# A change to a kernel

A Trainium2 kernel in raw Bass. Each change is traced through the code before it is run; then its result is given, and at the end why.

## The inputs

From the reference program:

~~~python
D_MODEL = 2048
BATCH = 1
SEQ = 512
DEPTH = 1
CHUNK = 64
Q_BLOCK = 128
N_MIXERS = 3
N_HEADS = 4
HEAD_DIM = 256
ATTN_WIDTH = N_HEADS * HEAD_DIM
DIFF_QK_DIM = HEAD_DIM // 2
D_FF = -(-8 * D_MODEL // (3 * 256)) * 256
RMS_EPS = 1e-6
DIFF_EPS = 1e-5
ALIBI_MAX_EXP = 8.0
HI = lax.Precision.HIGHEST
kernel_name = "chunk_causal_hybrid_fox_stickbreak_diffattn"
_drawn_inputs = setup_inputs
def setup_inputs(seed: int = 0) -> dict:
    key = jax.random.key(seed)
    keys = jax.random.split(key, 20)
    D, H, A = D_MODEL, N_HEADS, ATTN_WIDTH
    n_fox = len(range(0, DEPTH, N_MIXERS))
    n_sb = len(range(1, DEPTH, N_MIXERS))
    n_diff = len(range(2, DEPTH, N_MIXERS))
    def nrm(i, shape, scale):
        return jax.random.normal(keys[i], shape, jnp.float32) * scale
    return {
        "x": nrm(0, (BATCH, SEQ, D), 1.0),
        "norm_mix": 1.0 + nrm(1, (DEPTH, D), 0.02),
        "fox_w_in": nrm(2, (n_fox, D, 3 * A + H), D ** -0.5),
        "fox_b_f": 2.0 + nrm(3, (n_fox, H), 0.5),
        "fox_w_out": nrm(4, (n_fox, A, D), A ** -0.5),
        "sb_w_in": nrm(5, (n_sb, D, 3 * A), D ** -0.5),
        "sb_w_out": nrm(6, (n_sb, A, D), A ** -0.5),
        "diff_w_in": nrm(7, (n_diff, D, 3 * A), D ** -0.5),
        "diff_lambda_q1": nrm(8, (n_diff, DIFF_QK_DIM), 0.1),
        "diff_lambda_k1": nrm(9, (n_diff, DIFF_QK_DIM), 0.1),
        "diff_lambda_q2": nrm(10, (n_diff, DIFF_QK_DIM), 0.1),
        "diff_lambda_k2": nrm(11, (n_diff, DIFF_QK_DIM), 0.1),
        "diff_subln": 1.0 + nrm(12, (n_diff, HEAD_DIM), 0.02),
        "diff_w_out": nrm(13, (n_diff, A, D), A ** -0.5),
        "norm_ffn": 1.0 + nrm(14, (DEPTH, D), 0.02),
        "ffn_w_gate_up": nrm(15, (DEPTH, D, 2 * D_FF), D ** -0.5),
        "ffn_w_down": nrm(16, (DEPTH, D_FF, D), D_FF ** -0.5),
        "final_norm": 1.0 + nrm(17, (D,), 0.02),
    }
def setup_inputs(seed=0):
    import zlib
    import numpy as np
    out = dict(_drawn_inputs(seed))
    spreads = {}
    factors = {'norm_mix': 4.331, 'norm_ffn': 4.0, 'final_norm': 2.822}
    for name, (base, spread) in spreads.items():
        noise = np.random.default_rng([zlib.crc32(name.encode()), seed]).standard_normal(out[name].shape)
        drawn = base * np.exp(spread * noise) if base else spread * noise
        out[name] = __import__('jax').numpy.asarray(drawn.astype(out[name].dtype))
    for name, factor in factors.items():
        out[name] = (out[name] * factor).astype(out[name].dtype)
    return out
~~~

## The kernel

This version passes the check below. Parts that the changes do not touch are left out, as marked.

~~~python
from contextlib import ExitStack
import concourse.bass as bass
from concourse import mybir
F32 = mybir.dt.float32
F32R = mybir.dt.float32r
ALU = mybir.AluOpType
ACT = mybir.ActivationFunctionType
AX = mybir.AxisListType.X
P = 128
SLAB = 2048
RAW = 3
RING = 2
BANK = 512
RMS_EPS = 1e-6
FLT_MAX = 3.4028234e38
QK, VV = 4, 2
PER_HEAD = QK + VV
PASSES = ((0, 0), (0, 1), (1, 0))
class At:
    def __init__(self, off, per=0, i=0):
        assert per % (RAW * RING) == 0
        self.off, self.per, self.i = off, per, i
        self.raw, self.ring = off % RAW, off % RING
    def count(self, more=0):
        return self.per * self.i + (self.off + more)
    def landed(self):
        return (16 * (self.per // RAW)) * self.i + 16 * (self.off // RAW + 1)
    def plus(self, j):
        return At(self.off + j, self.per, self.i)
HALF = 256
# ... lines 31 to 44 left out
        self.first = 8 + 7 * self.nth if r is None else 7 * u
# ... lines 46 to 78 left out
    def count(self, e):
        return counted(SEVENS, SEVENS, self.r, 7 * self.j + self.step(e))
# ... lines 81 to 100 left out
def fox_layer(nc, x, norm_mix, w_in, b_f, w_out, norm_ffn, w_gu, w_down, norm_out, out):
    _, S, D = x.shape
    H = b_f.shape[1]
    A = w_out.shape[1]
    HD = A // H
    F = w_down.shape[1]
    NT, ND = S // P, D // P
# ... lines 108 to 114 stand in the diff
    SCALE = HD ** -0.5
    FIRST_WO = PER_HEAD * H
    FIRST_FFN = FIRST_WO + 2 * NC
# ... lines 118 to 127 left out
    w_in_v = w_in.rearrange("a (c p) n -> p (a c) n", p=P)
# ... lines 129 to 134 left out
    with ExitStack() as ctx:
        def sb(name, shape, dt=F32):
            return ctx.enter_context(nc.sbuf_tensor(name, shape, dt))
        def sem(name):
            return ctx.enter_context(nc.semaphore(name))
        def f32(ap):
            return ap.bitcast(F32)
# ... lines 142 to 155 left out
        hT_both = sb("hT", [P, 2, ND, S], F32R)
        split_both = sb("split", [P, 2, RING, SLAB], F32R)
        hT = [hT_both[:, part, :, :] for part in range(2)]
        split = [split_both[:, part, :, :] for part in range(2)]
        raw = sb("raw", [P, RAW, SLAB])
# ... lines 161 to 178 left out
        xres = xres_flat[:].rearrange("p (t d) -> p t d", d=D)
# ... lines 180 to 182 left out
        vT = sb("vT", [P, NH, S])
        decay_h = sb("decay_h", [P, S], F32R)
        tmp = sb("tmp", [P, 4, BANK])
# ... lines 186 to 188 left out
        wf = sb("wf", [P, ND, H])
        rows = sb("rows", [P, H, 4])
        row_of = sb("row_of", [P, 8])
        head_of = sb("head_of", [P, H])
        bf_all = sb("bf_all", [P, H])
        bf = sb("bf", [P, 1])
# ... lines 195 to 203 stand in the diff
        var = sb("var", [P, NT])
        rstd = sb("rstd", [P, NT])
        warm = f32(decay_s[:])
        ps = ctx.enter_context(nc.psum_tensor("ps", [P, 8, BANK], F32))
        PROJ = (0, 1)
        PVB = (2, 3)
        GATE = PVB[0]
# ... lines 211 to 219 stand in the diff
                                        for t in (hT_both, oT_both, split_both))
        s3_flat = s3_both[:, :].rearrange("p (n a) -> p n a", n=2)
        A11, A12, A21, A22 = (halves(hT_flat, at * SLAB) for at in range(4))
        S1, S2 = halves(oT_flat, 0), halves(oT_flat, SLAB)
        S3, S4 = halves(s3_flat, 0), halves(split_flat, SLAB)
        SEVEN = ((A11, 0), (S1, 1), (S2, 0), (A12, 3), (S3, 0), (S4, 2), (A22, 0))
# ... lines 226 to 271 left out
        DOWN_SEVEN = ((0, 0, 0, 1), (1, 1, 1, 1), (0, 0, 1, -1), (1, 0, 1, 1), (0, 1, 1, -1), (2, 0, 0, 1), (0, 1, 0, 1))
        def y_pair(dn, e):
            _, half, second, _ = DOWN_SEVEN[e]
# ... lines 275 to 278 left out
        LAST_UNIT = Unit(GROUPS - 2, G - 1)
        x_in = [sem(f"x_in{i}") for i in range(NT)]
        gain_in = sem("gain_in")
        wf_in = sem("wf_in")
        bf_in = sem("bf_in")
        raw_in = [sem(f"raw_in{i}") for i in range(RAW)]
        part_in = [sem(f"part_in{i}") for i in range(6)]
        out_done = sem("out_done")
        hi_ready = sem("hi_ready")
        lo_ready = sem("lo_ready")
        slab_used = sem("slab_used")
        const_set = sem("const_set")
        sq_done = sem("sq_done")
        stat = sem("stat")
# ... lines 293 to 300 stand in the diff
        h_turned = sem("h_turned")
        hT_hi = sem("hT_hi")
        hT_done = sem("hT_done")
        pad_hi = sem("pad_hi")
        pad_lo = sem("pad_lo")
        warmed = sem("warmed")
        f_done = sem("f_done")
        gate_v = sem("gate_v")
# ... lines 309 to 312 left out
        v_taken = sem("v_taken")
# ... lines 314 to 363 left out
        d_seeded = sem("d_seeded")
        block = ctx.enter_context(nc.Block())
        def tmp_row(tb):
# ... lines 367 to 395 stand in the diff
                eng.wait_ge(slab_used, at.per * at.i + (n + 1))
            elif n < FIRST_FFN:
                cb, second = divmod(n - FIRST_WO, 2)
                if second:
                    eng.wait_ge(y_done, NT * (cb + 1))
                else:
                    eng.wait_ge(slab_used, FIRST_WO + cb + 1)
            else:
                eng.wait_ge(slab_used, FIRST_WO + NC + (n - FIRST_FFN) + 1)
        def slab(halves, at, part, tile, cols):
            return halves[part][:, at.ring, tile * cols:(tile + 1) * cols]
        @block.sync
        def _(sp):
            def load(at, view, source, first=False):
                if not first:
                    sp.wait_ge(lo_ready, at.count(1 - RAW))
# ... lines 412 to 434 stand in the diff
                a = At(FIRST_WO + j)
                cb, kt = j // 2, (j % 2) * (NK // 2)
                load(a, tile_of(a, BANK), w_out_v[:, kt:kt + NK // 2, cb * BANK:(cb + 1) * BANK])
            for j in range(2):
                load(At(FIRST_FFN + j), tile_of(At(FIRST_FFN + j), P), w_gu_v[:, :, j * F:j * F + P])
            def load_part(r, name, i):
                n, _ = place(r, name, i)
                if name == "plain":
                    up, second, u = i % 4 >= 2, i % 2, 1 + i // 4
                else:
                    up, second, u = name in ("B12", "B22"), name in ("B21", "B22"), i
# ... lines 446 to 557 left out
            for tb in range(NT):
                for q, ready, count in ((2, out_act, 1), (0, out_act, 2), (1, out_dve, 1), (3, out_dve, 2)):
                    sp.wait_ge(ready, 2 * tb + count)
                    sp.dma_start(out_v[:, tb, q * BANK:(q + 1) * BANK], y(tb, q)).then_inc(out_done, 16)
            sp.wait_ge(out_done, 16 * NT * NC)
# ... lines 563 to 573 stand in the diff
            nc.gpsimd.affine_select(out=bound[:], in_=bound[:], compare_op=ALU.is_ge, fill=-FLT_MAX, base=0,
                                    pattern=[[-1, P]], channel_multiplier=1).then_inc(const_set, 1)
            nc.gpsimd.affine_select(out=rows[:], in_=rows[:], compare_op=ALU.not_equal, fill=1.0, base=0,
                                    pattern=[[-32, H], [-1, 4]], channel_multiplier=1).then_inc(const_set, 1)
# ... lines 578 to 583 left out
            for norm in range(2):
                for tb in range(NT):
# ... lines 586 to 589 left out
                    else:
                        pool.wait_ge(sq_done, NT + NT * NC * norm - NT + tb + 1)
                        step(nc.gpsimd.tensor_tensor(out=pairs[:], in0=sumsq[:, tb, 0:2], in1=sumsq[:, tb, 2:4],
                                                     op=ALU.add))
                        step(nc.gpsimd.tensor_tensor(out=v1, in0=pairs[:, 0:1], in1=pairs[:, 1:2], op=ALU.add))
                        total = v1
# ... lines 596 to 608 stand in the diff
                x1, x2 = (slot(place(at.r, name, at.u)[0]) for name in (into, other))
                nc.gpsimd.tensor_tensor(out=turn_of[:], in0=half[:], in1=half[:], op=ALU.add).then_inc(part_turns, 1)
                pool.dma_start(x1, x2, accum_op=ALU.add).then_inc(done, 16)
# ... lines 612 to 682 left out
                sum_of_two(tb)
            for first in (0, 2):
                mean_of_three(first)
# ... lines 686 to 692 stand in the diff
                act.wait_ge(raw_in[at.raw], at.landed())
# ... lines 694 to 712 stand in the diff
                    nc.scalar.activation(tmp_row(tb), ps[:, SC[tb], 0:(tb + 1) * P], ACT.Exp,
                                         bias=negmax[:, tb:tb + 1],
                                         accum_out=rowsum[:, tb:tb + 1]).then_inc(exp_done, 1)
# ... lines 716 to 721 left out
            def take_pT(h):
                for b in range(PT_BANKS):
                    act.wait_ge(pt_done, PT_BANKS * h + (b + 1))
                    nc.scalar.activation(pT[0][:, b * BANK:b * BANK + pt_cols[b]], ps[:, SC[b], 0:pt_cols[b]],
                                         ACT.Copy).then_inc(pt_hi, 1)
            def take_o(h):
                for d in range(NH):
# ... lines 729 to 735 stand in the diff
                fresh = before is None
                if not fresh:
                    split_hi(at.plus(1))
                    softmax(before)
# ... lines 740 to 749 left out
                take_qk(h, at, 2)
                split_hi(at.plus(4))
                if not fresh:
# ... lines 753 to 765 stand in the diff
                act.wait_ge(gate_s, 2)
                nc.scalar.activation(tmp[:, 3, :], tmp[:, 2, :], ACT.Ln, bias=1.0).then_inc(gate_s, 1)
            def square_x(tb):
                act.wait_ge(x_in[tb], 16)
                if tb >= 2:
                    act.wait_ge(sq_done, tb - 1)
# ... lines 772 to 796 stand in the diff
            with act.Fori(1, H) as h:
                head(At(0, PER_HEAD, h), h, before=h - 1)
            wo = At(FIRST_WO)
# ... lines 800 to 815 left out
            for cb in range(NC - 1):
# ... lines 817 to 820 left out
                if cb < NC - 2:
                    split_hi(wo.plus(2 * cb + 4))
            last = NC - 1
            def square_last(tb):
# ... lines 825 to 838 stand in the diff
            def scale_out(tb, cb):
                act.wait_ge(rstd_ready, NT * 2 + tb + 1)
                act.wait_ge(weighted, (0 if cb else NT) + tb + 1)
                nc.scalar.activation(y(tb, cb), y(tb, cb), ACT.Copy,
                                     scale=rstd[:, tb:tb + 1]).then_inc(out_act, 1)
# ... lines 844 to 1055 left out
        @block.vector
        def _(dve):
            def split_lo(at):
# ... lines 1059 to 1079 stand in the diff
            def softmax(h):
                for tb in range(NT):
                    dve.wait_ge(s_done, NT * h + (tb + 1))
# ... lines 1083 to 1099 left out
            def take_pT(h):
                for b in range(PT_BANKS):
                    at = slice(b * BANK, b * BANK + pt_cols[b])
                    dve.wait_ge(pt_hi, PT_BANKS * h + (b + 1))
                    nc.vector.tensor_tensor(pT[1][:, at], ps[:, SC[b], 0:pt_cols[b]], f32(pT[0][:, at]),
                                            ALU.subtract).then_inc(pt_ready, 1)
            def take_o(h):
                for d in range(NH):
# ... lines 1108 to 1114 stand in the diff
                                               ALU.mult, ALU.subtract).then_inc(qk_done, 1)
            def head(at, h, head_col, before=None):
                fresh = before is None
# ... lines 1118 to 1124 stand in the diff
                nc.vector.tensor_scalar(decay_h[:], f32(decay_s[:]), head_col, None,
# ... lines 1126 to 1155 stand in the diff
            dve.wait_ge(stat, 2)
            nc.vector.tensor_scalar(row_of[:, 6:8], row_of[:, 2:4], -1.0, None, ALU.mult).then_inc(stat, 1)
            nc.vector.tensor_tensor(row_of[:, 4:5], row_of[:, 0:1], row_of[:, 1:2], ALU.add).then_inc(stat, 1)
            nc.vector.tensor_tensor(row_of[:, 5:6], row_of[:, 2:3], row_of[:, 3:4], ALU.add).then_inc(stat, 1)
            z, soft, logs, cum, mixed = tmp[:, 0, :], tmp[:, 3, :], tmp[:, 1, :], tmp[:, 2, :], tmp[:, 3, :]
# ... lines 1161 to 1165 left out
            def gate_sums():
                def by_part(t):
                    return t.rearrange("p (n t) -> p n t", n=2)
                dve.wait_ge(f_done, 1)
                nc.vector.tensor_copy(by_part(logs), ps[:, GATE:GATE + 2, HALF:S]).then_inc(gate_v, 1)
                dve.wait_ge(gate_v, 1)
                nc.vector.tensor_tensor(by_part(cum), ps[:, GATE:GATE + 2, 0:HALF], by_part(logs),
                                        ALU.add).then_inc(gate_v, 1)
# ... lines 1174 to 1205 stand in the diff
            wo = At(FIRST_WO)
            split_lo(wo.plus(1))
            softmax(H - 1)
# ... lines 1209 to 1211 left out
            def add(count, cb, bank, tb):
# ... lines 1213 to 1216 left out
            for cb in range(NC - 1):
# ... lines 1218 to 1221 left out
                if cb < NC - 2:
                    split_lo(wo.plus(2 * cb + 4))
            cb = NC - 1
            dve.wait_ge(x_in[cb], 32)
# ... lines 1226 to 1244 stand in the diff
                for cb in (1, 3):
                    nc.vector.scalar_tensor_tensor(y(tb, cb), y(tb, cb), rstd[:, tb:tb + 1],
                                                   gain_out[:, cb * BANK:(cb + 1) * BANK],
                                                   ALU.mult, ALU.mult).then_inc(out_dve, 1)
# ... lines 1249 to 1455 left out
            def fourth_piece(i):
# ... lines 1457 to 1461 left out
                step(into, into, f32(S2[0][:, c]), ALU.add)
                dve.wait_ge(s_sum, 24 + 3 * i + 2)
                step(into, into, f32(S2[1][:, c]), ALU.add)
# ... lines 1465 to 1471 stand in the diff
            sum_piece(1)
            sum_piece(2)
            named_lo(None, 2, "plain", 2)
# ... lines 1475 to 1513 left out
        def _(pe):
            def products(bank, stationary, moving, tiles, first=True, last=True):
                for t in tiles:
                    for sp, mp in PASSES:
                        ins = nc.tensor.matmul(bank, stationary(sp, t), moving(mp, t),
# ... lines 1519 to 1540 stand in the diff
                pe.wait_ge(qk_done, QK * h + QK)
                for tb in range(NT):
                    t, keys = slice(tb * P, (tb + 1) * P), (tb + 1) * P
                    bank = ps[:, SC[tb], 0:keys]
# ... lines 1545 to 1548 left out
            def turn_v(h):
                pe.wait_ge(v_taken, VV * h + VV)
                for b in range(2):
                    for tb in (2 * b, 2 * b + 1):
                        for d in range(NH):
                            col = (tb % 2) * HD + d * P
                            ins = nc.tensor.transpose(ps[:, PVB[b], col:col + P], vT[:, d, tb * P:(tb + 1) * P],
# ... lines 1556 to 1577 left out
            def head(at, h, before=None):
# ... lines 1579 to 1590 left out
                for j in range(3, PER_HEAD):
                    pe.wait_ge(qk_done, QK * h + (j - 1))
                    project(at.plus(j), PROJ[j % 2]).then_inc(slab_used, 1)
            def stay_warm(n, bank=PROJ[0]):
# ... lines 1595 to 1628 stand in the diff
            wo = At(FIRST_WO)
            def mix(cb, tb, tiles, first=False, last=False):
                at = wo.plus(2 * cb)
                return products(ps[:, YB[cb % 2][tb], :], lambda part, k: oT[part][:, k, tb * P:(tb + 1) * P],
                                lambda part, k: slab(split, at.plus(k // 4), part, k % 4, BANK),
                                tiles, first=first, last=last)
# ... lines 1635 to 1649 left out
            for tb in range(NT):
                ins = mix(0, tb, late, last=True)
                ins.then_inc(y_done, 1)
            def half(cb, part, tb):
# ... lines 1654 to 1656 left out
                ins = mix(cb, tb, range(4 * part, 4 * part + 4), first=part == 0, last=part == 1)
                if part == 1:
                    ins.then_inc(y_done, 1)
                elif tb == NT - 1:
                    ins.then_inc(slab_used, 1)
            for cb in range(1, NC - 1):
                for part in range(2):
                    for tb in range(NT):
# ... lines 1665 to 1676 stand in the diff
                for k in tiles:
                    for part in range(2):
                        nc.tensor.matmul(out, slab(split, at, 0, k, P), h_ffn[part][:, h, k, :],
                                         start=k == 0 and part == 0, stop=False)
                pe.wait_ge(lo_ready, at.count(1))
                for k in tiles:
                    ins = nc.tensor.matmul(out, slab(split, at, 1, k, P), h_ffn[0][:, h, k, :],
                                           start=False, stop=k == ND - 1)
                return ins
            def plain_part(n, bank, second):
# ... lines 1687 to 1692 left out
                for k in range(QK8):
                    for part in range(2):
                        ins = nc.tensor.matmul(out, ring(None, 0, n)[:, k * P:(k + 1) * P], h_ffn[part][:, :, QK8 * second + k, :],
# ... lines 1696 to 1739 left out
            def down_product(dn, e):
# ... lines 1741 to 1750 left out
                def passes(part_of_t, parts_of_s, tiles, ends):
                    for i in range(dn.pairs):
                        for tile in tiles:
                            for part in parts_of_s:
                                ins = nc.tensor.matmul(
# ... lines 1756 to 1766 left out
                        passes(1, range(1), [tile], True).then_inc(d_product, 1)
                    return
                passes(0, range(2), range(2), False).then_inc(d_highs, 1)
# ... lines 1770 to 1781 stand in the diff
                plain_part(n, GU[(n // 4 + 1) % 2][n // 2 % 2], n % 2)
            unit(Unit(None, PLAIN))
# ... lines 1784 to 1820 left out
~~~

## The check

Each version is built for the chip and then run in the instruction-level simulator with its race detector on. The run must end, and the outputs must be finite and agree with the reference within bounds. A version can fail by a data race, a semaphore race, a deadlock, NaN or inf, wrong values, a read of memory that it has not written, or a refusal by the build. The simulator fills memory that was never written with NaN and refuses most reads of bytes that still belong to an earlier tile. The race detector takes semaphore waits and drains, with what follows from them, as order. Queue order serves between TensorE's matmuls and transposes, except in the row-tile case below; on another engine it does not order a compute instruction's write after an earlier compute instruction's read, whatever the distance. It also counts as data races, when nothing orders them, two engines on one PSUM bank and 32-partition quadrant, reads included; two matmuls from different row tiles of one tiling mode into one bank and quadrant; and two Pool instructions in which different Q7 cores both read or both write the same 16 partitions, the cores being counted from each operand's start partition. A wait on an engine's compute instruction covers its earlier compute instructions. Most reads of SBUF or PSUM bytes last written under another tensor's name are refused, padding included.

## Change 1, to the kernel above

~~~diff
--- before.py
+++ after.py
@@ -108,7 +108,6 @@
     NH = HD // P
     NK = A // P
     NC = D // BANK
-    OWN = (3, 4)
     G = 4
     GROUPS = F // P // G
     FFN = 3 * G
@@ -195,9 +194,10 @@
         negmax = sb("negmax", [P, NT])
         rowsum = sb("rowsum", [P, NT])
         rinv = sb("rinv", [P, NT])
-        sb("mixer_rest", [P, 248])
+        root_row = sb("root_row", [P, S])
         ident = sb("ident", [P, P])
         half = sb("half", [P, 1])
+        gain_col = sb("gain_col", [P, ND])
         turn_of = sb("turn_of", [P, 1])
         sumsq = sb("sumsq", [P, NT, NC])
         pairs = sb("pairs", [P, 2])
@@ -211,9 +211,12 @@
         SC = (4, 5, 6, 7)
         YB = ((0, 1, 7, 4), (2, 3, 5, 6))
         GU = ((2, 3), (0, 1))
+        TURN_BANKS = ((2, 0, 3, 1, 4, 5, 6, 7), (1, 4, 5, 6, 7, 1, 4, 5))
+        FIVE = 5
         def flat(t):
             return t[:, :, :].rearrange("p a b -> p (a b)")
         h_ffn = [flat(t).rearrange("p (h k t) -> p h k t", k=ND, t=HALF) for t in hT]
+        h_both = hT_both[:, :, :, :].rearrange("p n a b -> p n (a b)").rearrange("p n (h k t) -> p n h k t", k=ND, t=HALF)
         def halves(both, at):
             return [both[:, part, at:at + SLAB] for part in range(2)] + [both[:, :, at:at + SLAB]]
         hT_flat, oT_flat, split_flat = (t[:, :, :, :].rearrange("p n a b -> p n (a b)")
@@ -293,8 +296,17 @@
         var_step = sem("var_step")
         rstd_ready = sem("rstd_ready")
         h_ready = sem("h_ready")
-        scaled = sem("scaled")
-        h_pool = sem("h_pool")
+        gain_turned = sem("gain_turned")
+        gain_taken = sem("gain_taken")
+        x_turned = sem("x_turned")
+        x_hi = sem("x_hi")
+        x_lo = sem("x_lo")
+        first_hi = sem("first_hi")
+        first_lo = sem("first_lo")
+        root_spread = sem("root_spread")
+        root_turned = sem("root_turned")
+        root_set = sem("root_set")
+        rescaled = sem("rescaled")
         weighted = sem("weighted")
         out_act = sem("out_act")
         out_dve = sem("out_dve")
@@ -367,29 +379,20 @@
             return tmp[:, :, :].rearrange("p a b -> p (a b)")[:, p_at[tb]:p_at[tb] + (tb + 1) * P]
         pad = oT[0][:, 0:4, :].rearrange("p a b -> p (a b)").rearrange("p (k n) -> p k n", n=P)
         LOW = 16
-        def own_chunks(norm, tb, q):
-            return NT * sum(OWN[:norm]) + OWN[norm] * tb + q + 1
-        def shared_chunks(norm, tb, q):
-            return NT * (norm * NC - sum(OWN[:norm])) + (NC - OWN[norm]) * tb + q - OWN[norm] + 1
-        def wait_normalised(eng, norm, tb, q):
-            if q < OWN[norm]:
-                eng.wait_ge(h_ready, own_chunks(norm, tb, q))
-            else:
-                eng.wait_ge(h_pool, shared_chunks(norm, tb, q))
         COMPLETE = [(0, 2), (1, 2), (0, 0), (1, 0), (0, 3), (0, 1), (1, 3), (1, 1)]
         def squared(q, tile):
             return NT + NT * NC + 2 * q + tile + 1
         def y(tb, cb):
             return xres[:, tb, cb * BANK:(cb + 1) * BANK]
-        def turned(norm, tb, q):
-            if norm == 0 and tb == 1:
-                return (PROJ + PVB)[q], 0
-            before = tb - 1 if norm or tb != 2 else 0
-            return (YB[0] if norm else SC)[q], NT * NC * norm + NC * before + q + 1 if tb else 0
-        def turned_to(part, norm, tb, q):
-            if norm:
-                return h_ffn[part][:, tb // 2, 4 * q:4 * q + 4, (tb % 2) * P:(tb % 2 + 1) * P]
-            return hT[part][:, 4 * q:4 * q + 4, tb * P:(tb + 1) * P]
+        def turned(tb, q):
+            return YB[0][q], NC * (tb - 1) + q + 1 if tb else 0
+        def turned_to(part, tb, q):
+            return h_ffn[part][:, tb // 2, 4 * q:4 * q + 4, (tb % 2) * P:(tb % 2 + 1) * P]
+        def chunk_of(h, c):
+            return ps[:, TURN_BANKS[h][c // 2], (c % 2) * HALF:(c % 2 + 1) * HALF]
+        gain_rows = tmp[:, 0, 0:P]
+        def piece(t, j):
+            return t[:, 0, j * BANK:(j + 1) * BANK]
         def wait_used(eng, at):
             n = at.off
             if n < FIRST_WO:
@@ -412,23 +415,24 @@
                 sp.dma_start(view, source).then_inc(raw_in[at.raw], 16)
             def tile_of(at, cols):
                 return raw[:, at.raw, :].rearrange("p (k n) -> p k n", n=cols)
-            def load_head(h):
+            def load_head(h, start=0):
                 at = At(0, PER_HEAD, h)
-                for j in range(PER_HEAD):
+                for j in range(start, PER_HEAD):
                     a = at.plus(j)
                     col = h * HD + ((j // NH) * A + (j % NH) * P)
                     load(a, tile_of(a, P), w_in_v[:, :, bass.ds(col, P)],
                          first=isinstance(h, int) and j < RAW)
-            for tb in range(NT):
+            def load_x(tb):
                 sp.dma_start(xres[:, tb, :], x_v[:, tb, :]).then_inc(x_in[tb], 16)
-                if tb == 0:
-                    sp.dma_start(gain[:], norm_mix.rearrange("a d -> (a d)").partition_broadcast(P)
-                                 ).then_inc(gain_in, 16)
-                if tb == 1:
-                    with nc.allow_non_contiguous_dma(reason="the gate's four columns"):
-                        sp.dma_start(wf[:], w_in_v[:, :, 3 * A:3 * A + H]).then_inc(wf_in, 16)
+            load_x(0)
+            load_x(1)
+            with nc.allow_non_contiguous_dma(reason="the gate's four columns"):
+                sp.dma_start(wf[:], w_in_v[:, :, 3 * A:3 * A + H]).then_inc(wf_in, 16)
+            load(At(0), tile_of(At(0), P), w_in_v[:, :, 0:P], first=True)
+            load_x(2)
+            load_x(3)
             sp.dma_start(bf_all[:], b_f.rearrange("a h -> (a h)").partition_broadcast(P)).then_inc(bf_in, 16)
-            load_head(0)
+            load_head(0, 1)
             with sp.Fori(1, H) as h:
                 load_head(h)
             for j in range(2 * NC):
@@ -563,11 +567,12 @@
         @block.gpsimd
         def _(pool):
             nc.gpsimd.memset(warm, 0.0).then_inc(const_set, 1)
+            nc.gpsimd.memset(gain_rows, 0.0).then_inc(const_set, 1)
             nc.gpsimd.memset(half[:], -0.5).then_inc(const_set, 1)
             nc.gpsimd.memset(ident[:], 0.0).then_inc(const_set, 1)
             nc.gpsimd.memset(bound[:], FLT_MAX).then_inc(const_set, 1)
             nc.gpsimd.memset(rows[:], 0.0).then_inc(const_set, 1)
-            pool.wait_ge(const_set, 5)
+            pool.wait_ge(const_set, 6)
             nc.gpsimd.affine_select(out=ident[:], in_=ident[:], compare_op=ALU.not_equal, fill=1.0, base=0,
                                     pattern=[[-1, P]], channel_multiplier=1).then_inc(const_set, 1)
             nc.gpsimd.memset(oT[0][:, 0:4, :].bitcast(F32), 0.0).then_inc(const_set, 1)
@@ -596,13 +601,6 @@
                     step(nc.gpsimd.tensor_scalar(v1, total, 1.0 / D, RMS_EPS, ALU.mult, ALU.add))
                     nc.gpsimd.tensor_tensor(out=rstd[:, tb:tb + 1], in0=v1, in1=half[:],
                                             op=ALU.pow).then_inc(rstd_ready, 1)
-                    if tb == 0:
-                        pool.wait_ge(gain_in, 16 * (norm + 1))
-                    for q in range(OWN[norm], NC):
-                        pool.wait_ge(scaled, shared_chunks(norm, tb, q))
-                        nc.gpsimd.tensor_tensor(out=tmp[:, q, :], in0=tmp[:, q, :],
-                                                in1=gain[:, q * BANK:(q + 1) * BANK],
-                                                op=ALU.mult).then_inc(h_pool, 1)
             def part_by_dma(at, j, into, other, done):
                 if at.r is not None or j:
                     pool.wait_ge(part_turns, counted(2, 8, at.r, 2 * at.nth + j))
@@ -686,7 +684,8 @@
                 mean_of_three(first + 1)
                 mean_of_four(first)
                 mean_of_four(first + 1)
-        CONSTS = 9
+        CONSTS = 10
+        IDENT = 7
         @block.scalar
         def _(act):
             def split_hi(at, first=False):
@@ -694,19 +693,17 @@
                 if not first:
                     wait_used(act, at.plus(-RING))
                 nc.scalar.activation(split[0][:, at.ring, :], raw[:, at.raw, :], ACT.Copy).then_inc(hi_ready, 1)
-            def take_hT(norm, tb, chunks=range(NC)):
-                for q in chunks:
-                    act.wait_ge(h_turned, 4 * NT * norm + 4 * tb + q + 1)
-                    nc.scalar.activation(turned_to(0, norm, tb, q),
-                                         ps[:, turned(norm, tb, q)[0], :].rearrange("p (c t) -> p c t", t=P),
+            def take_hT(tb):
+                for q in range(NC):
+                    act.wait_ge(h_turned, NC * tb + q + 1)
+                    nc.scalar.activation(turned_to(0, tb, q),
+                                         ps[:, turned(tb, q)[0], :].rearrange("p (c t) -> p c t", t=P),
                                          ACT.Copy).then_inc(hT_hi, 1)
-            def scale(norm, tb):
-                act.wait_ge(rstd_ready, NT * norm + tb + 1)
-                for q in range(OWN[norm], NC):
-                    if tb:
-                        act.wait_ge(h_turned, 4 * NT * norm + 4 * tb + q - 3)
-                    nc.scalar.activation(tmp[:, q, :], y(tb, q), ACT.Copy,
-                                         scale=rstd[:, tb:tb + 1]).then_inc(scaled, 1)
+            def take_x(h, chunks=range(ND)):
+                for c in chunks:
+                    act.wait_ge(x_turned, 8 * h + c // 2 + 1)
+                    nc.scalar.activation(h_ffn[0][:, h, c, :], chunk_of(h, c), ACT.Copy,
+                                         scale=gain_col[:, c:c + 1]).then_inc(x_hi, 1)
             def softmax(h):
                 for tb in range(NT):
                     act.wait_ge(max_ready, NT * h + (tb + 1))
@@ -729,7 +726,7 @@
                     act.wait_ge(pv_done, NH * h + (d + 1))
                     nc.scalar.activation(oT[0][:, h * NH + d, :], ps[:, PVB[d], :], ACT.Copy).then_inc(o_hi, 1)
             def take_qk(h, at, j):
-                wait_used(act, at.plus(j))
+                act.wait_ge(rescaled, QK * h + (j + 1))
                 nc.scalar.activation(qk[j // NH][0][:, j % NH, :], ps[:, PROJ[j % 2], :], ACT.Copy,
                                      scale=SCALE if j < NH else 1.0).then_inc(qk_hi, 1)
             def head(at, h, before=None):
@@ -753,13 +750,9 @@
                     take_o(before)
                 take_qk(h, at, 3)
                 split_hi(at.plus(5))
-                for j in range(VV):
-                    wait_used(act, at.plus(QK + j))
-                    nc.scalar.activation(vT[:, j, :], ps[:, PROJ[j % 2], :], ACT.Copy).then_inc(v_taken, 1)
-                    if j == 0:
-                        split_hi(at.plus(6))
+                split_hi(at.plus(6))
             def gate_softplus():
-                act.wait_ge(gate_v, 4)
+                act.wait_ge(gate_v, 5)
                 nc.scalar.activation(tmp[:, 1, :], tmp[:, 0, :], ACT.Abs).then_inc(gate_s, 1)
                 act.wait_ge(gate_s, 1)
                 nc.scalar.activation(tmp[:, 2, :], tmp[:, 1, :], ACT.Exp, scale=-1.0).then_inc(gate_s, 1)
@@ -772,25 +765,27 @@
                 nc.scalar.activation(oT[1][:, NC * (tb % 2):NC * (tb % 2) + NC, :],
                                      xres[:, tb, :].rearrange("p (c n) -> p c n", n=BANK),
                                      ACT.Square, accum_out=sumsq[:, tb, 0:1]).then_inc(sq_done, 1)
+            act.wait_ge(const_set, 2)
+            act.dma_start(gain_rows[0:ND, :], norm_mix.rearrange("a (c p) -> (a c) p", p=P)).then_inc(gain_in, 16)
+            act.wait_ge(gain_turned, 1)
+            nc.scalar.activation(gain_col[:], ps[:, TURN_BANKS[0][0], 0:ND], ACT.Copy).then_inc(gain_taken, 1)
             square_x(0)
-            scale(0, 0)
-            take_hT(0, 0, range(0, NC // 2))
-            square_x(1)
-            take_hT(0, 0, range(NC // 2, NC))
+            act.wait_ge(gain_taken, 1)
+            take_x(0, range(0, 4))
             act.wait_ge(wf_in, 16)
             act.wait_ge(const_set, CONSTS)
             for r in range(4):
                 nc.scalar.activation(pad[:, :, r::32], wf[:], ACT.Copy).then_inc(pad_hi, 1)
-            scale(0, 1)
-            take_hT(0, 1)
+            take_x(0, range(4, ND))
+            act.wait_ge(raw_in[0], 16)
+            for j in range(4):
+                nc.scalar.activation(piece(split[0], j), piece(raw, j),
+                                     ACT.Copy).then_inc(first_hi if j < 3 else hi_ready, 1)
+            take_x(1)
+            split_hi(At(1), first=True)
+            square_x(1)
             square_x(2)
             square_x(3)
-            scale(0, 2)
-            split_hi(At(0), first=True)
-            take_hT(0, 2)
-            scale(0, 3)
-            take_hT(0, 3)
-            split_hi(At(1), first=True)
             act.wait_ge(gate_v, 2)
             act.dma_start(tmp[0:P - LOW, 3, :], tmp[LOW:P, 2, :]).then_inc(gate_moved, 16)
             head(At(0, PER_HEAD, 0), 0)
@@ -825,14 +820,14 @@
                 square(NT * last + tb + 1, last, tb, ps[:, YB[last % 2][tb], :])
             square_last(0)
             square_last(1)
-            take_hT(1, 0)
+            take_hT(0)
             square_last(2)
-            take_hT(1, 1)
+            take_hT(1)
             split_hi(wo.plus(2 * NC))
             split_hi(wo.plus(2 * NC + 1))
             square_last(3)
-            take_hT(1, 2)
-            take_hT(1, 3)
+            take_hT(2)
+            take_hT(3)
             def finish(tb):
                 scale_out(tb, 2)
                 scale_out(tb, 0)
@@ -1059,21 +1054,26 @@
                 dve.wait_ge(hi_ready, at.count(1))
                 nc.vector.tensor_tensor(split[1][:, at.ring, :], raw[:, at.raw, :],
                                         f32(split[0][:, at.ring, :]), ALU.subtract).then_inc(lo_ready, 1)
-            def take_hT(norm, tb):
-                for q in range(4):
-                    n = 4 * NT * norm + 4 * tb + q
-                    dve.wait_ge(hT_hi, n + 1)
-                    nc.vector.tensor_tensor(turned_to(1, norm, tb, q),
-                                            ps[:, turned(norm, tb, q)[0], :].rearrange("p (c t) -> p c t", t=P),
-                                            f32(turned_to(0, norm, tb, q)),
+            def take_hT(tb):
+                for q in range(NC):
+                    dve.wait_ge(hT_hi, NC * tb + q + 1)
+                    nc.vector.tensor_tensor(turned_to(1, tb, q),
+                                            ps[:, turned(tb, q)[0], :].rearrange("p (c t) -> p c t", t=P),
+                                            f32(turned_to(0, tb, q)),
                                             ALU.subtract).then_inc(hT_done, 1)
-            def normalise(norm, tb):
-                dve.wait_ge(rstd_ready, NT * norm + tb + 1)
+            def take_x(h, chunks=range(ND)):
+                for c in chunks:
+                    dve.wait_ge(x_hi, ND * h + c + 1)
+                    nc.vector.scalar_tensor_tensor(h_ffn[1][:, h, c, :], chunk_of(h, c), gain_col[:, c:c + 1],
+                                                   f32(h_ffn[0][:, h, c, :]), ALU.mult,
+                                                   ALU.subtract).then_inc(x_lo, 1)
+            def normalise(tb):
+                dve.wait_ge(rstd_ready, NT + tb + 1)
                 if tb == 0:
-                    dve.wait_ge(gain_in, 16 * (norm + 1))
-                for q in range(OWN[norm]):
+                    dve.wait_ge(gain_in, 16 * 2)
+                for q in range(NC):
                     if tb:
-                        dve.wait_ge(h_turned, 4 * NT * norm + 4 * tb + q - 3)
+                        dve.wait_ge(h_turned, NC * tb + q - 3)
                     nc.vector.scalar_tensor_tensor(tmp[:, q, :], y(tb, q),
                                                    rstd[:, tb:tb + 1], gain[:, q * BANK:(q + 1) * BANK],
                                                    ALU.mult, ALU.mult).then_inc(h_ready, 1)
@@ -1108,7 +1108,13 @@
                     dve.wait_ge(o_hi, NH * h + (d + 1))
                     nc.vector.tensor_tensor(oT[1][:, h * NH + d, :], ps[:, PVB[d], :],
                                             f32(oT[0][:, h * NH + d, :]), ALU.subtract).then_inc(o_ready, 1)
-            def take_qk(h, j):
+            def rescale(h, at, j, out, done):
+                wait_used(dve, at.plus(j))
+                nc.vector.tensor_tensor(out, ps[:, PROJ[j % 2], :], root_row[:], ALU.mult).then_inc(done, 1)
+            def take_v_rows(h, at, j):
+                rescale(h, at, QK + j, vT[:, j, :], v_taken)
+            def take_qk(h, at, j):
+                rescale(h, at, j, ps[:, PROJ[j % 2], :], rescaled)
                 dve.wait_ge(qk_hi, QK * h + (j + 1))
                 hi, lo = (part[:, j % NH, :] for part in qk[j // NH])
                 nc.vector.scalar_tensor_tensor(lo, ps[:, PROJ[j % 2], :], SCALE if j < NH else 1.0, f32(hi),
@@ -1118,7 +1124,7 @@
                 if not fresh:
                     split_lo(at.plus(1))
                     softmax(before)
-                take_qk(h, 0)
+                take_qk(h, at, 0)
                 split_lo(at.plus(2))
                 if fresh:
                     gate_decay()
@@ -1126,30 +1132,31 @@
                                         ALU.mult).then_inc(decay_ready, 1)
                 if not fresh:
                     take_v(before)
-                take_qk(h, 1)
+                take_qk(h, at, 1)
                 split_lo(at.plus(3))
                 if not fresh:
                     take_pT(before)
-                take_qk(h, 2)
+                take_qk(h, at, 2)
                 split_lo(at.plus(4))
                 if not fresh:
                     take_o(before)
-                take_qk(h, 3)
+                take_qk(h, at, 3)
                 split_lo(at.plus(5))
+                take_v_rows(h, at, 0)
                 split_lo(at.plus(6))
-            normalise(0, 0)
-            take_hT(0, 0)
-            normalise(0, 1)
+                take_v_rows(h, at, 1)
+            dve.wait_ge(gain_taken, 1)
+            take_x(0, range(0, 4))
             for r in range(4):
                 dve.wait_ge(pad_hi, r + 1)
                 nc.vector.tensor_tensor(pad[:, :, LOW + r::32], wf[:], f32(pad[:, :, r::32]),
                                         ALU.subtract).then_inc(pad_lo, 1)
-            take_hT(0, 1)
-            normalise(0, 2)
-            split_lo(At(0))
-            take_hT(0, 2)
-            normalise(0, 3)
-            take_hT(0, 3)
+            take_x(0, range(4, ND))
+            for j in range(4):
+                dve.wait_ge(first_hi if j < 3 else hi_ready, j + 1 if j < 3 else 1)
+                nc.vector.tensor_tensor(piece(split[1], j), piece(raw, j), f32(piece(split[0], j)),
+                                        ALU.subtract).then_inc(first_lo if j < 3 else lo_ready, 1)
+            take_x(1)
             split_lo(At(1))
             nc.vector.reduce_sum(head_of[:], rows[:], AX).then_inc(stat, 1)
             nc.vector.reduce_sum(row_of[:, 0:4], rows[:].rearrange("p h r -> p r h"), AX).then_inc(stat, 1)
@@ -1174,32 +1181,41 @@
             def gate_decay():
                 dve.wait_ge(gate_moved, 16)
                 dve.wait_ge(gate_v, 2)
-                nc.vector.tensor_scalar(z, cum, bf[:, 0:1], None, ALU.add).then_inc(gate_v, 1)
+                nc.vector.tensor_tensor(cum[0:P - LOW, :], cum[0:P - LOW, :], mixed[0:P - LOW, :],
+                                        ALU.add).then_inc(gate_v, 1)
                 dve.wait_ge(gate_v, 3)
-                nc.vector.tensor_tensor(z[0:P - LOW, :], z[0:P - LOW, :], mixed[0:P - LOW, :],
-                                        ALU.add).then_inc(gate_v, 1)
+                nc.vector.tensor_tensor(z, cum, root_row[:], ALU.mult).then_inc(gate_v, 1)
+                dve.wait_ge(gate_v, 4)
+                nc.vector.tensor_scalar(z, z, bf[:, 0:1], None, ALU.add).then_inc(gate_v, 1)
                 dve.wait_ge(gate_s, 3)
                 nc.vector.scalar_tensor_tensor(logs, z, 0.0, soft, ALU.min, ALU.subtract).then_inc(gate_v, 1)
-                dve.wait_ge(gate_v, 5)
+                dve.wait_ge(gate_v, 6)
                 nc.vector.memset(z, 1.0).then_inc(gate_v, 1)
-                dve.wait_ge(gate_v, 6)
+                dve.wait_ge(gate_v, 7)
                 nc.vector.tensor_tensor_scan(cum, z, logs, 0.0, ALU.mult, ALU.add).then_inc(gate_v, 1)
-                dve.wait_ge(gate_v, 7)
+                dve.wait_ge(gate_v, 8)
                 nc.vector.tensor_copy(decay_h[:], cum).then_inc(gate_v, 1)
-                dve.wait_ge(gate_v, 8)
+                dve.wait_ge(gate_v, 9)
                 nc.vector.tensor_tensor(logs, cum, f32(decay_h[:]), ALU.subtract).then_inc(gate_v, 1)
                 dve.wait_ge(stat, 5)
                 nc.vector.tensor_scalar(mixed, f32(decay_h[:]), row_of[:, 0:1], row_of[:, 5:6], ALU.mult,
                                         ALU.add).then_inc(gate_v, 1)
                 nc.vector.tensor_scalar(z, f32(decay_h[:]), row_of[:, 6:7], row_of[:, 4:5], ALU.mult,
                                         ALU.add).then_inc(gate_v, 1)
-                dve.wait_ge(gate_v, 11)
+                dve.wait_ge(gate_v, 12)
                 nc.vector.scalar_tensor_tensor(decay_t[:], logs, row_of[:, 1:2], mixed, ALU.mult,
                                                ALU.add).then_inc(gate_v, 1)
                 nc.vector.scalar_tensor_tensor(decay_s[:], logs, row_of[:, 7:8], z, ALU.mult,
                                                ALU.add).then_inc(gate_v, 1)
-                dve.wait_ge(gate_v, 13)
+                dve.wait_ge(gate_v, 14)
             gate_sums()
+            for tb in range(NT):
+                dve.wait_ge(rstd_ready, tb + 1)
+                nc.vector.tensor_scalar(vT[:, 0, tb * P:(tb + 1) * P], warm[:, 0:P], rstd[:, tb:tb + 1], None,
+                                        ALU.add).then_inc(root_spread, 1)
+            dve.wait_ge(root_turned, 1)
+            nc.vector.tensor_copy(root_row[:], ps[:, SC[0], :]).then_inc(root_set, 1)
+            dve.wait_ge(root_set, 1)
             head(At(0, PER_HEAD, 0), 0, head_of[:, 0:1])
             with dve.Fori(1, H) as h:
                 head(At(0, PER_HEAD, h), h, head_of[:, bass.ds(h, 1)], before=h - 1)
@@ -1226,19 +1242,19 @@
             def add_last(tb):
                 add(NT * cb + tb + 1, cb, YB[cb % 2][tb], tb)
             add_last(0)
-            normalise(1, 0)
+            normalise(0)
             add_last(1)
-            take_hT(1, 0)
-            normalise(1, 1)
+            take_hT(0)
+            normalise(1)
             add_last(2)
-            take_hT(1, 1)
-            normalise(1, 2)
+            take_hT(1)
+            normalise(2)
             add_last(3)
             split_lo(wo.plus(2 * NC))
-            normalise(1, 3)
+            normalise(3)
             split_lo(wo.plus(2 * NC + 1))
-            take_hT(1, 2)
-            take_hT(1, 3)
+            take_hT(2)
+            take_hT(3)
             def finish(tb):
                 dve.wait_ge(rstd_ready, NT * 2 + tb + 1)
                 dve.wait_ge(gain_in, 16 * 3)
@@ -1465,7 +1481,7 @@
             def fourth_low(i):
                 c = slice(i * S, (i + 1) * S)
                 low(S4[1][:, c], qq[:], f32(S4[0][:, c]), 12 + i + 1)
-            dve.wait_ge(hT_done, 4 * NT * 2)
+            dve.wait_ge(hT_done, NC * NT)
             sum_piece(0)
             named_lo(None, 0, "plain", 0)
             named_lo(None, 1, "plain", 1)
@@ -1519,22 +1535,37 @@
                                                start=first and t == tiles[0] and (sp, mp) == PASSES[0],
                                                stop=last and t == tiles[-1] and (sp, mp) == PASSES[-1])
                 return ins
-            def turn(norm, tb):
+            def turn(tb):
                 for q in range(4):
-                    bank, used = turned(norm, tb, q)
-                    wait_normalised(pe, norm, tb, q)
+                    bank, used = turned(tb, q)
+                    pe.wait_ge(h_ready, NC * tb + q + 1)
                     if used:
                         pe.wait_ge(hT_done, used)
                     for c in range(4):
                         ins = nc.tensor.transpose(ps[:, bank, c * P:(c + 1) * P],
                                                   tmp[:, q, c * P:(c + 1) * P], ident[:])
                     ins.then_inc(h_turned, 1)
-            ALL = slice(0, S)
-            EARLY, LATE = slice(0, S // 2), slice(S // 2, S)
-            def project(at, bank, tokens=ALL, tiles=range(ND)):
-                pe.wait_ge(lo_ready, at.count(1))
-                return products(ps[:, bank, tokens], lambda part, k: slab(split, at, part, k, P),
-                                lambda part, k: hT[part][:, k, tokens], tiles, first=tiles[0] == 0,
+            def turn_x(tb, chunks=range(ND)):
+                h, second = divmod(tb, 2)
+                pe.wait_ge(x_in[tb], 16)
+                for c in chunks:
+                    if h and not second and c % 2 == 0:
+                        if c >= 2 * FIVE:
+                            pe.wait_ge(x_lo, ND + c - 2 * FIVE + 2)
+                        else:
+                            pe.wait_ge(x_lo, 2 * TURN_BANKS[0].index(TURN_BANKS[1][c // 2]) + 2)
+                    ins = nc.tensor.transpose(chunk_of(h, c)[:, second * P:(second + 1) * P],
+                                              xres[:, tb, c * P:(c + 1) * P], ident[:])
+                    if second and c % 2 == 1:
+                        ins.then_inc(x_turned, 1)
+            BOTH = slice(0, 2)
+            EARLY, LATE = 0, 1
+            def project(at, bank, h=BOTH, tiles=range(ND), wait=True):
+                if wait:
+                    pe.wait_ge(lo_ready, at.count(1))
+                out = ps[:, bank, :].rearrange("p (h t) -> p h t", t=HALF)
+                return products(out[:, h, :], lambda part, k: slab(split, at, part, k, P),
+                                lambda part, k: h_ffn[part][:, h, k, :], tiles, first=tiles[0] == 0,
                                 last=tiles[-1] == ND - 1)
             def scores(h):
                 pe.wait_ge(decay_ready, h + 1)
@@ -1595,34 +1626,44 @@
                 for _ in range(n):
                     ins = nc.tensor.matmul(ps[:, bank, :], warm[:, 0:P], warm, start=True, stop=True)
                 ins.then_inc(warmed, 1)
-            def gate(tokens, tiles):
-                out = ps[:, GATE + (tokens == LATE), :].rearrange("p (n t) -> p n t", n=2)
-                for k in tiles:
-                    ins = nc.tensor.matmul(out, pad[:, k, :], hT_both[:, :, k, tokens], start=k == 0, stop=k == ND - 1)
+            def gate(h):
+                out = ps[:, GATE + h, :].rearrange("p (n t) -> p n t", n=2)
+                pe.wait_ge(x_lo, ND * h + 2)
+                for k in range(ND):
+                    pe.wait_ge(x_lo, ND * h + k + 1)
+                    ins = nc.tensor.matmul(out, pad[:, k, :], h_both[:, :, h, k, :], start=k == 0, stop=k == ND - 1)
                 return ins
             first = At(0)
             pe.wait_ge(const_set, 1)
-            stay_warm(4)
+            stay_warm(4, SC[3])
+            pe.wait_ge(const_set, IDENT)
+            pe.wait_ge(gain_in, 16)
+            nc.tensor.transpose(ps[:, TURN_BANKS[0][0], 0:P], gain_rows, ident[:]).then_inc(gain_turned, 1)
+            pe.wait_ge(gain_taken, 1)
+            turn_x(0)
+            turn_x(1)
             pe.wait_ge(const_set, CONSTS)
-            turn(0, 0)
-            stay_warm(4)
-            pe.wait_ge(warmed, 2)
-            turn(0, 1)
-            pe.wait_ge(hT_done, 4)
-            stay_warm(2, SC[0])
-            pe.wait_ge(hT_done, 4 * (NT // 2))
             pe.wait_ge(pad_lo, 4)
-            gate(EARLY, range(0, 3 * ND // 4))
-            pe.wait_ge(warmed, 3)
-            turn(0, 2)
-            gate(EARLY, range(3 * ND // 4, ND))
-            project(first, PROJ[0], EARLY, range(0, ND // 2))
-            turn(0, 3)
-            project(first, PROJ[0], EARLY, range(ND // 2, ND))
-            pe.wait_ge(hT_done, 4 * NT)
-            gate(LATE, range(ND)).then_inc(f_done, 1)
+            gate(EARLY)
+            turn_x(2, range(0, 2 * FIVE))
+            for j in range(2):
+                pe.wait_ge(first_lo, j + 1)
+                project(first, PROJ[0], EARLY, range(4 * j, 4 * j + 4), wait=False)
+            turn_x(3, range(0, 2 * FIVE))
+            pe.wait_ge(first_lo, 3)
+            project(first, PROJ[0], EARLY, range(8, 12), wait=False)
+            project(first, PROJ[0], EARLY, range(12, ND))
+            for c in range(2 * FIVE, ND, 2):
+                turn_x(2, range(c, c + 2))
+                turn_x(3, range(c, c + 2))
+            gate(LATE).then_inc(f_done, 1)
             project(first, PROJ[0], LATE).then_inc(slab_used, 1)
-            project(first.plus(1), PROJ[1]).then_inc(slab_used, 1)
+            project(first.plus(1), PROJ[1], tiles=range(0, ND // 2))
+            pe.wait_ge(root_spread, NT)
+            for tb in range(NT):
+                ins = nc.tensor.transpose(ps[:, SC[0], tb * P:(tb + 1) * P], vT[:, 0, tb * P:(tb + 1) * P], ident[:])
+            ins.then_inc(root_turned, 1)
+            project(first.plus(1), PROJ[1], tiles=range(ND // 2, ND)).then_inc(slab_used, 1)
             head(At(0, PER_HEAD, 0), 0)
             with pe.Fori(1, H) as h:
                 head(At(0, PER_HEAD, h), h, before=h - 1)
@@ -1665,12 +1706,12 @@
                         half(cb, part, tb)
             for tb, part in ((0, 0), (1, 0), (0, 1), (1, 1), (2, 0)):
                 half(NC - 1, part, tb)
-            turn(1, 0)
+            turn(0)
             half(NC - 1, 1, 2)
             half(NC - 1, 0, 3)
-            turn(1, 1)
+            turn(1)
             half(NC - 1, 1, 3)
-            turn(1, 2)
+            turn(2)
             def early(at, bank, h, tiles=range(ND)):
                 out = ps[:, bank, h * HALF:(h + 1) * HALF]
                 pe.wait_ge(hi_ready, at.count(1))
@@ -1770,12 +1811,12 @@
                 pe.wait_ge(d_lo, dn.count(e) + 1)
                 passes(1, range(1), range(2), True).then_inc(d_product, 1)
             at = At(FIRST_FFN)
-            pe.wait_ge(hT_done, 4 * NT + 4 * (NT // 2))
+            pe.wait_ge(hT_done, NC * (NT // 2))
             early(at, GU[0][0], 0)
             early(at.plus(1), GU[0][1], 0, range(0, ND // 2))
-            turn(1, 3)
+            turn(3)
             early(at.plus(1), GU[0][1], 0, range(ND // 2, ND))
-            pe.wait_ge(hT_done, 4 * NT * 2)
+            pe.wait_ge(hT_done, NC * NT)
             early(at, GU[0][0], 1).then_inc(slab_used, 1)
             early(at.plus(1), GU[0][1], 1).then_inc(slab_used, 1)
             for n in range(8):
~~~

### Trace

1. Hunks in order.
 - `OWN` goes. `root_row` [P, S] and `gain_col` [P, ND] arrive, and `mixer_rest` goes.
 - `TURN_BANKS`, `FIVE` and `h_both` are added.
 - Semaphores `gain_turned` to `rescaled` replace `scaled` and `h_pool`.
 - Helpers `turned` and `turned_to` lose `norm`. `chunk_of`, `gain_rows` (tmp slot 0) and `piece` are new.
 - Sync: `load_x` is reordered and slab 0 is loaded early.
 - Pool: one more memset, waits of 6, and no gain multiply.
 - Scalar: `take_x`, the gain DMA, `rescaled`, pieces of slab 0, `CONSTS` 10 and `IDENT` 7.
 - Vector: `take_x`, `rescale`, pieces, shifted `gate_v` counts, the spread of rstd and `root_row`.
 - Tensor: `turn_x`, `project` over halves, `gate(h)`, the root transpose, and new `hT_done` totals.

2. Does `const_set` still count right? The order is warm 1, gain_rows 2, half 3, ident 4, bound 5, rows 6, ident select 7, oT memset 8, bound select 9, rows select 10. The waits of 2, 6, `IDENT` 7 and `CONSTS` 10 name those. The gain DMA writes `gain_rows[0:ND, :]` after `act.wait_ge(const_set, 2)`, so rows 16 to 127 hold zeros and nothing unwritten is transposed. The gain transpose lands in bank 2, and scalar copies columns 0:16. PE waits `gain_taken` 1 before `turn_x(0)`, so bank 2 is free.

3. Do the `x_turned` counts match? They increment only for `second and c % 2 == 1`. `turn_x(1)` gives 1 to 8. `turn_x(3, range(0, 10))` gives 9 to 13, and the three late pairs give 14 to 16. Scalar waits `8 * h + c // 2 + 1`: 1 for c=0 and c=1, 8 for c=15, and 9 for h=1, c=0. These agree.

4. Are turn banks reused safely by PE for h=1? The banks are 1, 4, 5, 6, 7, at indices 3, 4, 5, 6, 7 of the first row, so the waits are x_lo 8, 10, 12, 14, 16. For c=10, 12, 14 the waits are 18, 20, 22, by which h=1 chunks 0-1, 2-3 and 4-5 are taken. `gate(EARLY)` writes bank 2 after x_lo 2. `gate(LATE)` writes bank 3, whose chunks 4 and 5 were taken at x_lo 6. PROJ[0] is bank 0, free once `gate(EARLY)` has seen x_lo 16. PE against the readers is ordered.

5. Are the two readers of a bank ordered with each other? `chunk_of` puts chunks c=0 and c=1 in one bank: `ps[:, TURN_BANKS[h][c // 2], (c % 2) * HALF:...]`, thus bank 2, columns 0:256 and 256:512. Scalar at c=0 waits x_turned 1, reads bank 2 and sets x_hi to 1. Scalar at c=1 again waits only x_turned 1, already met, and reads bank 2 on all partitions. Vector at c=0 executes `dve.wait_ge(x_hi, ND * h + c + 1)`, which is x_hi 1, and reads bank 2 columns 0:256. So vector's read for c=0 follows x_hi 1, scalar's read for c=1 follows only x_turned 1, and neither waits for the other.

6. Can another line order them? Scalar's `take_x` has no wait on `x_lo`. Vector's c=0 wait is x_hi 1, not 2. Before `take_x(0, range(0, 4))` vector waits only `gain_taken` 1, which precedes both. The next scalar waits, `wf_in` and `const_set`, come after c=3 and concern nothing of vector's. The Trainium skill's PSUM page says that ScalarE and VectorE on one bank and 32-partition quadrant collide even when both only read and their columns are disjoint, and the check counts this as a race. The pair is unordered on every schedule.

7. Is it limited to c=0? In the middle, c=6 and c=7 share bank 1: vector starts c=6 on x_hi 7 while scalar reads c=7 under x_turned 4. Last, for h=1, c=14 and 15 share bank 5: vector waits x_hi 31 while scalar's c=15 waits x_turned 16, already required for c=14. Each pair has the same hole. The old `take_hT` did not: one scalar read covered a whole bank, vector followed through `hT_hi`, and scalar's next read went to another bank.

8. Do the slab 0 pieces close? Piece j covers 512 columns, four k tiles. `first_hi` runs 1 to 3, then `hi_ready` 1; `first_lo` runs 1 to 3, then `lo_ready` 1. PE uses tiles 0-3, 4-7 and 8-11 after first_lo 1, 2, 3, and tiles 12-15 after `lo_ready` 1. The EARLY half of bank 0 ends before LATE's `start=True` clears the bank's bits, so its sums stay.

9. Could the new start deadlock? PE's wait on x_lo 18 needs `take_x(1)`, which follows the pieces; those need `raw_in[0]` 16, loaded without a wait. x_turned 9 precedes that wait on PE. `root_spread` needs rstd for all four row blocks, which follows scalar's squares after `take_x(1)`; none of those waits for PE's later work. No cycle shows.

10. Root row: vector reads `warm` after `pad_hi` 1, which follows scalar's const_set 10. The transposes write bank 4 after `gate(LATE)` has seen x_lo 32. Vector then copies after `root_turned` 1 and waits `root_set` 1. `decay_s` is overwritten later, with the `warm` reads covered through `root_spread` and `root_turned`.

11. `gate_v`: sums 1 and 2, then 3, 4, 5, logs 6, memset 7, scan 8, copy 9, logs 10, mixed and z 11 and 12, decay_t and decay_s 13 and 14. Scalar's wait of 5 is z with its bias. For q and k, `rescale` writes PROJ in place after `slab_used`, scalar reads after `rescaled`, and vector reads again after `qk_hi`. The handover alternates. The hidden gain and x reloads are not judged.

12. Weighing: the counts, bank reuse by PE and arithmetic hold as far as printed. The one fault is the unordered scalar and vector reads of one bank in `take_x`, first met at c=0 and c=1 in bank 2, on every schedule. The forecast is a data race on a PSUM bank.

Verdict before the run: it fails with a data race (chance of passing: 9 in 100).

### Result

The version failed with a data race.

~~~text
PsumBankConflict: PSUM bank conflict (core 0): DVE READ(ps) and the earlier Activation READ(ps) both use PSUM bank 2, partitions 0-31, and nothing orders them: the earlier instruction is Activation instruction #5 and engine DVE is only synchronized with Activation instructions through #4.
Prior Instruction I-1011 : ACT Activation wait:S[x_turned]>=1 out=[dt.float32r@hT_set+256:[[16384, 128], [1, 256]]] in=[dt.float32@ps_set+1280:[[4096, 128], [1, 256]], 0, dt.float32@gain_col_set+1:[[16, 128], [1, 1]], 0] func=ActivationFunctionType.Copy  update:S[x_hi]++1
Current Instruction I-2500 : DVE TensorScalarPtr wait:S[x_hi]>=1 out=[dt.float32r@hT_set+8192:[[16384, 128], [1, 256]]] in=[dt.float32@ps_set+1024:[[4096, 128], [1, 256]], dt.float32@gain_col_set:[[16, 128], [1, 1]], dt.float32@hT_set:[[16384, 128], [1, 256]]] op0=AluOpType.mult reverse0=False op1=AluOpType.subtract reverse1=False apply_transpose=False is_tensor_scalar_addr=False is_scalar_tensor_tensor=True is_tensor_tensor_scan=False negate_second_output=False  update:S[x_lo]++1
~~~

## Trying a fix

Step 5 found it: Activation #5 (I-1011) reads chunk 1 of bank 2 from column 256, while DVE's I-2500 reads chunk 0 on `x_hi` 1, synchronized only through #4. Vector must wait for both scalar reads of a bank; `c | 1` also covers step 7's pairs.

~~~diff
--- before.py
+++ after.py
@@ -1064,5 +1064,5 @@
             def take_x(h, chunks=range(ND)):
                 for c in chunks:
-                    dve.wait_ge(x_hi, ND * h + c + 1)
+                    dve.wait_ge(x_hi, ND * h + (c | 1) + 1)
                     nc.vector.scalar_tensor_tensor(h_ffn[1][:, h, c, :], chunk_of(h, c), gain_col[:, c:c + 1],
                                                    f32(h_ffn[0][:, h, c, :]), ALU.mult,
~~~

Vector now waits for 2, 4, up to 32, so both scalar reads of a bank precede its own two. Scalar comes back to that bank only after PE has refilled it behind `x_lo`. Both scalar reads of a pair need the same `x_turned`, and every range has even ends, so no deadlock arises. The remaining risk is a fault the first one hid, in the unprinted reloads of x and gain. Chance of passing: 75 in 100.

The patched version passed the check.

The pass confirms that waiting for both scalar reads of a bank removes the conflict in every pair of `take_x`, and shows no second fault in the simulator; the patched version was not run on a chip. This cures the fault. It gives up only the overlap of vector's even-chunk read with scalar's odd-chunk read, which was the collision itself. The forecast's worry about reloads of x and gain was a guess at left-out lines.

## Why change 1 failed

The deciding rule comes from the check and from the Trainium skill's PSUM page: two engines on one bank and 32-partition quadrant conflict, reads included. Before the change, one scalar read took a whole bank, so the wait on that read covered the bank.

A chip would be harmed too if the reads overlap, which is likely, since scalar's second read comes straight after the first, whose completion releases vector (not run). The page reports a ScalarE read against a VectorE read raising `PSUM_COLLISION` on every execute measured, even at disjoint columns, with mostly wrong data for colliding readers.

The trace in hindsight. Step 5 decided it, by setting vector's wait for x_hi 1 beside scalar's unguarded read of c=1; step 6 closed the search for another ordering line. Recounted: step 7's c=6 has x_hi 7 and bank 1, and h=1, c=14 has x_hi 31 and bank 5; step 4's waits 8 to 16 and 18, 20, 22 stand; step 11's `gate_v` ends at 14. The patched version keeps the gain transpose in bank 2 and the `const_set`, `gate_v`, piece and root-row lines, so its pass supports steps 2 and 8 to 11 in the simulator. Step 11 left the hidden reloads unjudged; the pass showed no fault in them.

To carry over. When a hand-over between two engines is cut into chunks smaller than a PSUM bank, check that the accesses of the two engines to the same bank and 32-partition quadrant are ordered pair by pair, whichever comes first, and not only those to the same chunk. Here the second reader's wait for the first reader's last chunk in the bank gives that order.
